# A change to a kernel

A Trainium2 kernel in Tile. Each change is traced through the code before it is run; then its result is given, and at the end why.

## The inputs

From the reference program:

~~~python
D_MODEL = 1024
BATCH = 1
SEQ = 1024
DEPTH = 1
PLE_DIM = 256
N_HEADS = 8
N_KV = 2
HPG = N_HEADS // N_KV
HEAD_DIM = 64
ROT_DIM = HEAD_DIM // 4
ROPE_THETA = 500000.0
CMP_BLOCK = 32
CMP_STRIDE = 16
CMP_HIDDEN = 128
SEL_BLOCK = 64
SEL_TOPK = 16
WINDOW = 512
Q_BLOCK = 128
CONV_CH = 512
CONV_WIDTH = 31
FFN_DIM = 2816
FFN_CONV_WIDTH = 3
EPS = 1e-6
NEG = -1e30
FORCED_SCORE = 1e6
ATT_W = N_HEADS * HEAD_DIM
KV_W = N_KV * HEAD_DIM
IN_COLS = ATT_W + 6 * KV_W + 3 * N_HEADS + 2 * CONV_CH + 2 * D_MODEL
kernel_name = "hybrid_nsa_conformer_convffn_block"
_first_inputs = setup_inputs
_narrow_inputs = setup_inputs
~~~

The reference program's inputs, by name, type and shape:

~~~text
x: float32 [1, 1024, 1024]
p: float32 [1, 1, 1024, 256]
positions: int32 [1, 1024]
norm_mix_g: float32 [1, 1024]
w_in: float32 [1, 1024, 4376]
pe_k: float32 [1, 32, 64]
pe_v: float32 [1, 32, 64]
cmp_k_w1: float32 [1, 2048, 128]
cmp_k_w2: float32 [1, 128, 64]
cmp_v_w1: float32 [1, 2048, 128]
cmp_v_w2: float32 [1, 128, 64]
conv_dw_w: float32 [1, 31, 1, 512]
conv_dw_b: float32 [1, 512]
conv_ln_g: float32 [1, 512]
conv_ln_b: float32 [1, 512]
w_a: float32 [1, 512, 1024]
w_b: float32 [1, 512, 1024]
w_o: float32 [1, 1024, 1024]
norm_ffn_g: float32 [1, 1024]
w_up: float32 [1, 1024, 5632]
ffn_dw_w: float32 [1, 3, 1, 5632]
ffn_dw_b: float32 [1, 5632]
w_down: float32 [1, 2816, 1024]
norm_ple_g: float32 [1, 1024]
w_ple_gate: float32 [1, 1024, 1024]
w_ple_proj: float32 [1, 256, 1024]
norm_final_g: float32 [1024]
~~~

## The kernel

This version passes the check below. Parts that the changes do not touch are left out, as marked.

~~~python
from contextlib import ExitStack
import numpy as np
import concourse.bass as bass
import concourse.tile as tile
from concourse import mybir
from concourse._compat import with_exitstack
F32 = mybir.dt.float32
F32R = mybir.dt.float32r
BF16 = mybir.dt.bfloat16
I32 = mybir.dt.int32
AF = mybir.ActivationFunctionType
OP = mybir.AluOpType
AX = mybir.AxisListType
P = 128
T = 1024
D = 1024
KD = D // P
NCH = T // P
FFN = 2816
NF = FFN // P
CONV_CH = 512
CONV_W = 31
NEG = -1e30
EPS = 1e-6
N_CMP = 63
FG = 2
C_Q, C_KC, C_VC, C_SEL, C_WIN, C_GLU, C_GA, C_GB = 0, 512, 640, 768, 1024, 1304, 2328, 3352
O_GMIX, O_GFFN, O_GPLE, O_GFIN = 0, 8, 16, 24
O_CW = 32
O_CB = O_CW + 4 * CONV_W
O_LG = O_CB + 4
# ... lines 32 to 36 left out
N_PAR = O_PEV + 16
# ... lines 38 to 41 left out
PI_1 = 6.28125
PI_2 = 2029.0 / 2.0 ** 20
PI_3 = TWO_PI - PI_1 - PI_2
@with_exitstack
def block_kernel(ctx, tc, xT, pT, pos, par_d, w_in, ck1, ck2, cv1, cv2, w_a, w_b, w_o, w_up, w_down,
                 w_pg, w_pp, outT):
# ... lines 48 to 54 stand in the diff
        return sb.tile(shape, dt, name=f"{tag}_{count[0]}", tag=tag, bufs=BUFS.get(tag, 1))
    PB = {}
    psum = [None, None]
    def psum_banks(**banks):
        if psum[0] is not None:
            psum[0].__exit__(None, None, None)
        psum[0] = tc.tile_pool(name="ps", bufs=1, space=bass.MemoryType.PSUM, reuse_waits="tile")
        psum[1] = psum[0].__enter__()
        PB.clear()
        PB.update(banks)
    def ps(tag, shape):
        count[0] += 1
        return psum[1].tile(shape, F32, name=f"ps{tag}_{count[0]}", tag="ps" + tag, bufs=PB[tag])
    psum_banks(A=2, PT=2, O=1, F=1)
    def f(ap):
        return ap.bitcast(F32)
    def split_w(raw, shape, hi_tag="wh", lo_tag="wl"):
        hi = t(hi_tag, shape, F32R)
        lo = t(lo_tag, shape, F32R)
        nc.scalar.activation(hi, raw, AF.Copy)
        nc.gpsimd.tensor_tensor(lo, raw, f(hi), op=OP.subtract)
        return hi, lo
    def load_w(src, shape, hi_tag="wh", lo_tag="wl", raw_tag="raw"):
        raw = t(raw_tag, shape)
        nc.sync.dma_start(raw, src)
        return split_w(raw, shape, hi_tag, lo_tag)
    def mm3(out, lh, ll, rh, rl, start, stop):
        nc.tensor.matmul(out, lh, rh, start=start, stop=False)
        nc.tensor.matmul(out, lh, rl, start=False, stop=False)
        nc.tensor.matmul(out, ll, rh, start=False, stop=stop)
    def wcols(w, c0, n, k0=0, k1=KD):
        return w[k0 * P:k1 * P, c0:c0 + n].rearrange("(k p) c -> p k c", p=P)
    par = sb.tile([P, N_PAR], F32, name="par")
    nc.sync.dma_start(par, par_d)
    ident = sb.tile([P, P], F32, name="ident")
    nc.gpsimd.memset(ident, 0.0)
    nc.gpsimd.affine_select(out=ident, in_=ident, pattern=[[-1, P]], compare_op=OP.not_equal, fill=1.0,
                            base=0, channel_multiplier=1)
    ones = sb.tile([P, 1], F32, name="ones")
    nc.vector.memset(ones, 1.0)
    Rs = sb.tile([P, T], F32, name="Rs")
    rT = sb.tile([P, NCH], F32, name="rT")
# ... lines 97 to 106 stand in the diff
            pr = ps("PT", [P, 512])
            for c in range(4):
# ... lines 109 to 150 stand in the diff
    nc.gpsimd.affine_select(out=valid, in_=valid, pattern=[[0, 1]], compare_op=OP.is_ge, fill=0.0,
                            base=-31, channel_multiplier=1)
    NP = NCH + 1
    posi = sb.tile([P, NP], I32, name="posi")
    nc.vector.memset(posi, 0)
    nc.sync.dma_start(posi[:, 0:NCH], bass.AP(tensor=pos.tensor, offset=pos.offset, ap=[[1, P], [P, NCH]]))
    nc.sync.dma_start(posi[0:N_CMP, NCH:NP],
# ... lines 158 to 164 stand in the diff
    cosT = sb.tile([P, NP, 8], F32, name="cosT")
    sinT = sb.tile([P, NP, 8], F32, name="sinT")
    ang = tg[:, 16:16 + NP * 8].rearrange("p (c i) -> p c i", i=8)
    kk = tg[:, 128:128 + NP * 8].rearrange("p (c i) -> p c i", i=8)
    nc.vector.tensor_tensor(ang, posf[:, :, None].to_broadcast([P, NP, 8]),
                            inv[:, None, :].to_broadcast([P, NP, 8]), op=OP.mult)
    nc.vector.tensor_scalar(kk, ang, 1.0 / TWO_PI, MAGIC, op0=OP.mult, op1=OP.add)
    nc.vector.tensor_scalar(kk, kk, -MAGIC, None, op0=OP.add)
    for cst in (PI_1, PI_2, PI_3):
        nc.vector.scalar_tensor_tensor(ang, kk, -cst, ang, op0=OP.mult, op1=OP.add)
    PIF = 3.1415925
    nc.vector.tensor_scalar(ang, ang, PIF, -PIF, op0=OP.min, op1=OP.max)
    nc.scalar.activation(sinT, ang, AF.Sin)
    nc.vector.tensor_scalar(ang, ang, TWO_PI / 4, None, op0=OP.add)
    nc.vector.tensor_scalar(kk, ang, PIF, -TWO_PI, op0=OP.is_gt, op1=OP.mult)
    nc.vector.tensor_tensor(ang, ang, kk, op=OP.add)
    nc.vector.tensor_scalar(ang, ang, PIF, -PIF, op0=OP.min, op1=OP.max)
# ... lines 182 to 188 stand in the diff
            if len(shape) == 4:
                return a.rearrange("p (a b c) -> p a b c", b=shape[2], c=shape[3])
            if len(shape) == 3:
                return a.rearrange("p (a b) -> p a b", b=shape[2])
            return a
        tm = [vw(a) for a in tm]
        lo = (slice(None),) * (len(shape) - 1) + (slice(0, 8),)
        hi = (slice(None),) * (len(shape) - 1) + (slice(8, 16),)
        x1, x2 = v[lo], v[hi]
        e = nc.vector
        e.tensor_tensor(tm[0], x1, cos, op=OP.mult)
        e.tensor_tensor(tm[1], x2, sin, op=OP.mult)
        e.tensor_tensor(tm[2], x2, cos, op=OP.mult)
        e.tensor_tensor(tm[3], x1, sin, op=OP.mult)
        e.tensor_tensor(x1, tm[0], tm[1], op=OP.subtract)
        e.tensor_tensor(x2, tm[2], tm[3], op=OP.add)
    def z_tile(wh, wl, o=0):
        pz = ps("A", [P, T])
        for k in range(KD):
            for hf in range(2):
                s = slice(hf * 512, (hf + 1) * 512)
                mm3(pz[:, s], wh[:, k, o:o + P], wl[:, k, o:o + P], uh[k][:, s], ul[k][:, s],
                    k == 0, k == KD - 1)
        return pz
    pending = []
# ... lines 214 to 222 stand in the diff
        a = acc[j]
        w = cw[:, j, tap:tap + 1]
        if s == 0:
            nc.vector.tensor_scalar(a, y, w, par[:, O_CB + j:O_CB + j + 1], op0=OP.mult, op1=OP.add)
        else:
            nc.vector.scalar_tensor_tensor(a[:, s:], y[:, :T - s], w, a[:, s:], op0=OP.mult, op1=OP.add)
    def start_conv(j, y):
        acc[j] = t("H", [P, T])
        conv_tap(j, y, CONV_W - 1)
    for j in range(4):
        wa = w_first if j == 0 else load_w(wcols(w_in, C_GLU + j * P, P), [P, KD, P])
# ... lines 234 to 251 stand in the diff
        st = []
        def one(c):
            n = nt[c // 2][:, c % 2, :]
            pt = ps("PT", [P, CONV_CH])
            for j in range(4):
                cc = hf * 4 + c
                nc.tensor.transpose(pt[:, j * P:(j + 1) * P], acc[j][:, cc * P:(cc + 1) * P], ident)
            nc.scalar.activation(n, pt, AF.Copy)
# ... lines 260 to 263 left out
            rs = t("lrs", [P, 1])
            nc.vector.tensor_scalar(rs, mv[:, 1:2], EPS, None, op0=OP.add)
            nc.gpsimd.tensor_tensor(rs, rs, mhalf[:, 0:1], op=OP.pow)
            nc.vector.tensor_scalar(n, n, mv[:, 0:1], rs, op0=OP.subtract, op1=OP.mult)
        def back(j):
# ... lines 269 to 278 stand in the diff
        for c in range(4):
            pending.append(lambda c=c: one(c))
        for j in range(4):
            pending.append(lambda j=j: back(j))
    ln_half(0)
    ln_half(1)
    ga_d = dr.tile([D, T], F32, name="ga_d")
    gb_d = dr.tile([D, T], F32, name="gb_d")
    for j in range(KD):
        pz = z_tile(*load_w(wcols(w_in, C_GA + j * P, P), [P, KD, P]))
        g_t = t("Q", [P, T])
# ... lines 290 to 296 stand in the diff
        pz = z_tile(*load_w(wcols(w_in, col0, P), [P, KD, P]))
        zr = t("Q", [P, T])
        nc.vector.tensor_tensor(zr, pz, Rs, op=OP.mult)
        zv = zr.rearrange("p (m two) -> p two m", two=2)
        x32 = t("Q", [P, 2, 512])
        for pr in range(2):
            for g in range(2):
                nc.scalar.activation(x32[pr * 64:(pr + 1) * 64, g, :], zv[g * 64:(g + 1) * 64, pr, :], AF.Copy)
        xh, xl = split_w(x32, [P, 2, 512], "M", "M")
        w1v = w1.rearrange("(j p) h -> p j h", p=P)
        kt = t("K", [P, 1024])
        pacc = kt[:, 0:128]
        h1 = kt[:, 128:254].rearrange("p (n g) -> p n g", g=2)
        s = kt[:, 256:382].rearrange("p (n g) -> p n g", g=2)
        w2t = kt[:, 384:448]
        kv = kt[0:64, 512:640].rearrange("p (g d) -> p g d", d=64)
        kd = kt[0:64, 640:896].rearrange("p (g a d) -> p g a d", a=2, d=64)
        phid = ps("O", [P, N_CMP, 2])
# ... lines 315 to 320 stand in the diff
                if jj == 0:
# ... lines 322 to 328 stand in the diff
                    return x[:, :, jj:jj + 8 * (N_CMP - 1) + 1:8].rearrange("p g n -> p n g")
                mm3(phid, hi[:, j, :], lo[:, j, :], mv(xh), mv(xl), jj == 0, jj == 15)
        pbias = ps("F", [P, 1])
        nc.tensor.matmul(pbias, pacc, ones, start=True, stop=True)
        bias = t("cbias", [P, 1])
        nc.vector.tensor_copy(bias, pbias)
        nc.scalar.activation(h1, phid, AF.Identity, bias=bias)
        nc.vector.tensor_tensor(s, h1, h1, op=OP.mult)
        nc.vector.tensor_scalar(s, s, 0.044715, 1.0, op0=OP.mult, op1=OP.add)
        nc.vector.tensor_tensor(s, s, h1, op=OP.mult)
        nc.scalar.activation(s, s, AF.Tanh, scale=float(np.sqrt(2.0 / np.pi)))
        nc.vector.scalar_tensor_tensor(h1, s, 1.0, h1, op0=OP.add, op1=OP.mult)
        nc.sync.dma_start(w2t, w2)
        po = ps("F", [64, 2, 64])
# ... lines 343 to 345 left out
        nc.scalar.activation(kv[0:N_CMP], po[0:N_CMP], AF.Copy, scale=0.5)
        if is_k:
            rope(kv[:, :, 0:16], cosT[0:64, NCH:NP, :].to_broadcast([64, 2, 8]),
                 sinT[0:64, NCH:NP, :].to_broadcast([64, 2, 8]), [64, 2, 8])
            pk = ps("F", [P, 2, 64])
            nc.vector.tensor_copy(kd, kv[:, :, None, :].to_broadcast([64, 2, 2, 64]))
            for g in range(2):
                nc.tensor.transpose(pk[:, g, :], kd[:, g].rearrange("p a d -> p (a d)"), ident[0:64, 0:64])
            nc.scalar.activation(kcmp, pk, AF.Copy)
            nc.vector.tensor_tensor(kcmp[64:P], pk[64:P], f(kcmp[64:P]), op=OP.subtract)
        else:
# ... lines 357 to 365 stand in the diff
        for c in range(NCH):
            pz = ps("F" if c % 2 else "O", [P, n])
            for k in range(KD):
                wh, wl = hs[k // 4]
# ... lines 370 to 376 stand in the diff
        for g in range(2):
            kst[br, g] = t("K", [P, T], F32R)
        def evac(c, pz):
            z = zt[c // 4]
            nc.scalar.activation(z[:, c % 4, :], pz[:, 0:256], AF.Copy, scale=rT[:, c:c + 1])
            if n > 256:
                nc.scalar.activation(gates[:, c, :], pz[:, 256:n], AF.Tanh, scale=rTh[:, c:c + 1])
# ... lines 384 to 386 left out
            kview = z[:, :, 0:P].rearrange("p c (g d) -> p c g d", d=64)[:, :, :, 0:16]
            cs = slice(h4 * 4, h4 * 4 + 4)
            rope(kview, cosT[:, cs, None, :].to_broadcast([P, 4, 2, 8]),
                 sinT[:, cs, None, :].to_broadcast([P, 4, 2, 8]), [P, 4, 2, 8])
            vst[br, h4] = v = t("V", [P, 4, 2, P], F32R)
# ... lines 392 to 404 stand in the diff
        token_cols(c0, n, tags, evac)
    kv_branch("win", C_WIN, 280, ("wh", "wl"))
    kv_branch("sel", C_SEL, 256, ("Q", "PT"))
    nc.vector.tensor_scalar(gates, gates, 0.5, 0.5, op0=OP.mult, op1=OP.add)
    q_d = dr.tile([2, T, 256], F32, name="q_d")
    for g in range(2):
        def evac_q(c, pz, g=g):
            z = t("M", [P, 4, 64])
            nc.scalar.activation(z, pz, AF.Copy, scale=rTs[:, c:c + 1])
            rope(z[:, :, 0:16], cosT[:, c, None, :].to_broadcast([P, 4, 8]),
                 sinT[:, c, None, :].to_broadcast([P, 4, 8]), [P, 4, 8])
# ... lines 416 to 549 stand in the diff
    for j in range(4):
        cr = t("M", [P, T])
        nc.sync.dma_start(cr, c_d[j * P:(j + 1) * P, :])
        hi, lo = t("U", [P, T], F32R), t("U", [P, T], F32R)
        nc.scalar.activation(hi, cr, AF.Copy, scale=0.5)
        nc.vector.scalar_tensor_tensor(lo, cr, 0.5, f(hi), op0=OP.mult, op1=OP.subtract)
        ch.append(hi)
        cl.append(lo)
    def half_k(wd, j, xh, xl, w):
        pz = ps("A", [P, T])
        o = (j % 2) * P
        for k in range(4):
            for hf in range(2):
                s = slice(hf * 512, (hf + 1) * 512)
                mm3(pz[:, s], w[0][:, k, o:o + P], w[1][:, k, o:o + P], xh[k][:, s], xl[k][:, s], k == 0, k == 3)
        return pz
    for j in range(KD):
        if j % 2 == 0:
            w = load_w(wcols(w_b, j * P, 256, 0, 4), [P, 4, 256])
        pz = half_k(w_b, j, ch, cl, w)
        g_t = t("M", [P, T])
        nc.sync.dma_start(g_t, gb_d[j * P:(j + 1) * P, :])
        b = t("U", [P, T])
        nc.vector.scalar_tensor_tensor(b, g_t, 1.0, pz, op0=OP.add, op1=OP.mult)
        tb.append(b)
    oh, ol = [], []
    for k in range(4):
        hi, lo = t("K", [P, T], F32R), t("V", [P, T], F32R)
        nc.scalar.activation(hi, oT[k], AF.Copy)
# ... lines 579 to 585 stand in the diff
            w = load_w(wcols(w_a, j * P, 256, 0, 4), [P, 4, 256])
        pz = half_k(w_a, j, oh, ol, w)
        g_t = t("M", [P, T])
        nc.sync.dma_start(g_t, ga_d[j * P:(j + 1) * P, :])
        nc.vector.scalar_tensor_tensor(g_t, g_t, 1.0, pz, op0=OP.add, op1=OP.mult)
        nc.gpsimd.tensor_tensor(g_t, g_t, tb[j], op=OP.add)
        hi, lo = t(mtags[2 * j], [P, T], F32R), t(mtags[2 * j + 1], [P, T], F32R)
        nc.scalar.activation(hi, g_t, AF.Copy, scale=0.5)
        nc.vector.scalar_tensor_tensor(lo, g_t, 0.5, f(hi), op0=OP.mult, op1=OP.subtract)
        mh.append(hi)
        ml.append(lo)
# ... lines 597 to 603 stand in the diff
        nc.sync.dma_start(ht, xT[j * P:(j + 1) * P, :])
        pz = ps("A", [P, T])
        for k in range(KD):
            for hf in range(2):
                s = slice(hf * 512, (hf + 1) * 512)
                mm3(pz[:, s], w[0][:, k, :], w[1][:, k, :], mh[k][:, s], ml[k][:, s], k == 0, k == KD - 1)
# ... lines 610 to 616 stand in the diff
    def up_tile(cc):
        w = load_w(wcols(w_up, cc * P, P), [P, KD, P])
        pz = ps("A", [P, T])
        for k in range(KD):
            for hf in range(2):
                s = slice(hf * 512, (hf + 1) * 512)
                mm3(pz[:, s], w[0][:, k, :], w[1][:, k, :], vh[k][:, s], vl[k][:, s], k == 0, k == KD - 1)
        zr = t("U", [P, T])
        nc.vector.tensor_tensor(zr, pz, Rs, op=OP.mult)
        a = t("U", [P, T])
        fw = par[:, O_FW + 3 * cc:O_FW + 3 * cc + 3]
        nc.scalar.activation(a, zr, AF.Identity, scale=fw[:, 2:3], bias=par[:, O_FB + cc:O_FB + cc + 1])
# ... lines 629 to 642 stand in the diff
    def down_group(cs, fs):
        ws = [load_w(w_down[c * P:(c + 1) * P, :], [P, D], "Q", "PT") for c in cs]
        for j in range(KD):
            for hf in range(2):
                s = slice(hf * 512, (hf + 1) * 512)
                pd = ps("O" if hf else "PT", [P, 512])
                for i in range(len(cs)):
                    js = slice(j * P, (j + 1) * P)
                    mm3(pd, ws[i][0][:, js], ws[i][1][:, js], fs[i][0][:, s], fs[i][1][:, s], i == 0,
                        i == len(cs) - 1)
                nc.vector.tensor_tensor(h[j][:, s], h[j][:, s], pd, op=OP.add)
# ... lines 654 to 660 stand in the diff
    down_group(*prev)
    ph, pl = [], []
# ... lines 663 to 680 stand in the diff
        w = load_w(wcols(w_pg, j * P, P), [P, KD, P])
        pz = ps("A", [P, T])
        for k in range(KD):
            for hf in range(2):
                s = slice(hf * 512, (hf + 1) * 512)
                mm3(pz[:, s], w[0][:, k, :], w[1][:, k, :], vh[k][:, s], vl[k][:, s], k == 0, k == KD - 1)
        g_t = t("U", [P, T])
        nc.vector.tensor_tensor(g_t, pz, Rs, op=OP.mult)
        nc.scalar.activation(g_t, g_t, AF.Tanh, scale=0.5)
        for hf in range(2):
            s = slice(hf * 512, (hf + 1) * 512)
            pp = ps("O" if hf else "PT", [P, 512])
            o = (j % 4) * P
            for k in range(2):
# ... lines 695 to 706 stand in the diff
        nc.vector.scalar_tensor_tensor(h[j], h[j], par[:, O_GFIN + j:O_GFIN + j + 1], Rs, op0=OP.mult,
                                       op1=OP.mult)
        nc.sync.dma_start(outT[j * P:(j + 1) * P, :], h[j])
def kernel(x, p, positions, norm_mix_g, w_in, pe_k, pe_v, cmp_k_w1, cmp_k_w2, cmp_v_w1, cmp_v_w2, conv_dw_w,
           conv_dw_b, conv_ln_g, conv_ln_b, w_a, w_b, w_o, norm_ffn_g, w_up, ffn_dw_w, ffn_dw_b, w_down,
# ... lines 712 to 714 left out
    def cols(v):
# ... lines 716 to 719 left out
    packed = np.concatenate([
        cols(norm_mix_g[0]), cols(norm_ffn_g[0]), cols(norm_ple_g[0]), cols(norm_final_g),
        taps(conv_dw_w[0], CONV_W), cols(conv_dw_b[0]), cols(conv_ln_g[0]), cols(conv_ln_b[0]),
        taps(ffn_dw_w[0], 3), cols(ffn_dw_b[0]), cols(pe_k[0]), cols(pe_v[0])], axis=1)
    ins = [("xT", np.asarray(x)[0].T), ("pT", np.asarray(p)[0, 0].T), ("pos", np.asarray(positions)[0]),
           ("par", packed), ("w_in", w_in[0]), ("ck1", cmp_k_w1[0]), ("ck2", cmp_k_w2[0]),
# ... lines 726 to 729 left out
    for name, a in ins:
        a = np.ascontiguousarray(a)
        arrays[f"in_{name}"] = a
        args.append(nc.dram_tensor(f"in_{name}", a.shape, mybir.dt.from_np(a.dtype), kind="ExternalInput").ap())
    args.append(nc.dram_tensor("outT", (D, T), F32, kind="ExternalOutput").ap())
# ... lines 735 to 738 left out
~~~

## The check

Each version is built for the chip and then run in the instruction-level simulator with its race detector on. The run must end, and the outputs must be finite and agree with the reference within bounds. A version can fail by a data race, a semaphore race, a deadlock, NaN or inf, wrong values, a read of memory that it has not written, or a refusal by the build. The simulator fills memory that was never written with NaN and refuses most reads of bytes that still belong to an earlier tile. Tile gives a tile its slot at its first write; tiles of one tag take their slots in the order in which the code first writes them, while other ready work may be reordered; a deadlock over slots is found when the kernel is built.

## Change 1, to the kernel above

~~~diff
--- before.py
+++ after.py
@@ -48,7 +48,7 @@
     nc = tc.nc
     sb = ctx.enter_context(tc.tile_pool(name="sb", bufs=1))
     dr = ctx.enter_context(tc.tile_pool(name="dr", bufs=1, space=bass.MemoryType.DRAM))
-    BUFS = {"U": 16, "K": 4, "V": 4, "P": 6, "Q": 2, "PT": 2, "H": 4, "M": 4, "raw": 2, "wh": 2, "wl": 2}
+    BUFS = {"sums": 3, "nm": 4, "rr": 3, "U": 16, "K": 4, "V": 4, "PS": 4, "PW": 4, "Q": 2, "PT": 2, "H": 4, "M": 4, "raw": 2, "wh": 2, "wl": 2}
     count = [0]
     def t(tag, shape, dt=F32):
         count[0] += 1
@@ -97,10 +97,11 @@
     rTs = sb.tile([P, NCH], F32, name="rTs")
     mhalf = sb.tile([P, NCH], F32, name="mhalf")
     nc.vector.memset(mhalf, -0.5)
+    HALF = [slice(0, 512), slice(512, 1024)]
     def rstd(sq):
         pt = ps("F", [P, NCH])
         for c in range(NCH):
-            nc.tensor.matmul(pt[:, c:c + 1], sq[:, c * P:(c + 1) * P], ones, start=True, stop=True)
+            nc.tensor.matmul(pt[:, c:c + 1], sq[c // 4][:, (c % 4) * P:(c % 4 + 1) * P], ones, start=True, stop=True)
         nc.vector.tensor_scalar(rT, pt, 1.0 / D, EPS, op0=OP.mult, op1=OP.add)
         nc.gpsimd.tensor_tensor(rT, rT, mhalf, op=OP.pow)
         for hf in range(2):
@@ -109,42 +110,51 @@
                 cc = hf * 4 + c
                 nc.tensor.matmul(pr[:, c * P:(c + 1) * P], rT[:, cc:cc + 1].to_broadcast([P, P]), ident,
                                  start=True, stop=True)
-            nc.scalar.activation(Rs[:, hf * 512:(hf + 1) * 512], pr, AF.Copy)
-    def stream_in(j, src, goff, uh, ul, sq, tag="U"):
+            nc.scalar.activation(Rs[:, HALF[hf]], pr, AF.Copy)
+    def split_gain(j, src, goff, uh, ul):
         g = par[:, goff + j:goff + j + 1]
         nc.scalar.activation(uh, src, AF.Copy, scale=g)
         nc.vector.scalar_tensor_tensor(ul, src, g, f(uh), op0=OP.mult, op1=OP.subtract)
-        if j == 0:
-            nc.scalar.activation(sq, src, AF.Square)
-        else:
-            s = t(tag, [P, T])
-            nc.scalar.activation(s, src, AF.Square)
-            nc.gpsimd.tensor_tensor(sq, sq, s, op=OP.add)
+    def new_sq():
+        return [t("PW", [P, 512]) for _ in range(2)]
+    def add_sq(j, src, sq, eng):
+        for hf in range(2):
+            if j == 0:
+                nc.scalar.activation(sq[hf], src[:, HALF[hf]], AF.Square)
+            else:
+                s = t("PW", [P, 512])
+                nc.scalar.activation(s, src[:, HALF[hf]], AF.Square)
+                eng.tensor_tensor(sq[hf], sq[hf], s, op=OP.add)
     uh = [t("U", [P, T], F32R) for _ in range(KD)]
     ul = [t("U", [P, T], F32R) for _ in range(KD)]
-    sq = t("PT", [P, T])
+    sq = new_sq()
+    xts = []
     w_first = load_w(wcols(w_in, C_GLU, P), [P, KD, P])
     for k in range(KD):
         xt = t("H" if k < 4 else "M", [P, T])
         nc.sync.dma_start(xt, xT[k * P:(k + 1) * P, :])
-        stream_in(k, xt, O_GMIX, uh[k], ul[k], sq, "PT")
+        split_gain(k, xt, O_GMIX, uh[k], ul[k])
+        xts.append(xt)
+    for k in range(KD):
+        add_sq(k, xts[k], sq, nc.vector)
     rstd(sq)
     nc.vector.tensor_scalar(rTs, rT, 0.125, None, op0=OP.mult)
     rTh = sb.tile([P, NCH], F32, name="rTh")
     nc.vector.tensor_scalar(rTh, rT, 0.5, None, op0=OP.mult)
-    scr = t("P", [P, T])
-    msk = sb.tile([P, 9, P], BF16, name="msk")
+    scr = t("Q", [P, T])
+    msk = sb.tile([P, 6, P], BF16, name="msk")
     nc.gpsimd.memset(scr, 0.0)
     nc.gpsimd.affine_select(out=scr[:, 0:P], in_=scr[:, 0:P], pattern=[[-1, P]], compare_op=OP.is_ge,
                             fill=NEG, base=0, channel_multiplier=1)
     nc.gpsimd.affine_select(out=scr[:, P:2 * P], in_=scr[:, P:2 * P], pattern=[[1, P]],
                             compare_op=OP.is_gt, fill=NEG, base=0, channel_multiplier=-1)
-    cms = scr[:, 512:1024].rearrange("p (c n) -> p c n", n=64)
-    nc.gpsimd.affine_select(out=cms, in_=cms, pattern=[[P, NCH], [-16, 64]], compare_op=OP.is_ge,
-                            fill=NEG, base=-31, channel_multiplier=1)
+    cms = scr[:, 512:632]
+    nc.gpsimd.affine_select(out=cms, in_=cms, pattern=[[-16, 120]], compare_op=OP.is_ge, fill=NEG,
+                            base=16 * 56 - 31, channel_multiplier=1)
     nc.vector.memset(msk, 0.0)
-    nc.vector.tensor_copy(msk[:, 7:9, :], scr[:, 0:2 * P].rearrange("p (a b) -> p a b", b=P))
-    cmask = sb.tile([P, NCH, 64], BF16, name="cmask")
+    nc.vector.tensor_copy(msk[:, 5, :], scr[:, 0:P])
+    nc.vector.tensor_copy(msk[:, 0, :], scr[:, P:2 * P])
+    cmask = sb.tile([P, 120], BF16, name="cmask")
     nc.vector.tensor_copy(cmask, cms)
     valid = sb.tile([P, 1], F32, name="valid")
     nc.gpsimd.memset(valid, 1.0)
@@ -158,7 +168,7 @@
                       bass.AP(tensor=pos.tensor, offset=pos.offset + 31, ap=[[16, N_CMP], [1, 1]]))
     posf = sb.tile([P, NP], F32, name="posf")
     nc.vector.tensor_copy(posf, posi)
-    tg = t("P", [P, 256])
+    tg = t("PW", [P, 256])
     inv = tg[:, 0:8]
     for i in range(8):
         nc.vector.memset(inv[:, i:i + 1], INV_FREQ[i])
@@ -182,7 +192,7 @@
     nc.scalar.activation(cosT, ang, AF.Sin)
     def rope(v, cos, sin, shape):
         n = int(np.prod(shape[1:]))
-        tm = t("P", [P, 4, 64])
+        tm = t("PW", [P, 4, 64])
         tm = [tm[:, i, :] for i in range(4)]
         def vw(a):
             a = a[:shape[0], :n]
@@ -214,9 +224,8 @@
     def bg(n):
         for _ in range(min(n, len(pending))):
             pending.pop(0)()
-    cw = sb.tile([P, 4, CONV_W], F32, name="cw")
-    nc.vector.tensor_scalar(cw, par[:, O_CW:O_CW + 4 * CONV_W].rearrange("p (j k) -> p j k", k=CONV_W), 0.5,
-                            None, op0=OP.mult)
+    nc.vector.tensor_scalar(par[:, O_CW:O_CB], par[:, O_CW:O_CB], 0.5, None, op0=OP.mult)
+    cw = par[:, O_CW:O_CB].rearrange("p (j k) -> p j k", k=CONV_W)
     acc = [None] * 4
     def conv_tap(j, y, tap):
         s = CONV_W - 1 - tap
@@ -234,18 +243,16 @@
         pa = z_tile(*wa)
         ya = t("Q", [P, T])
         nc.vector.tensor_tensor(ya, pa, Rs, op=OP.mult)
-        bg(4)
         wb = load_w(wcols(w_in, C_GLU + 512 + j * P, P), [P, KD, P])
         pb = z_tile(*wb)
         yb = t("Q", [P, T])
         nc.vector.tensor_tensor(yb, pb, Rs, op=OP.mult)
         nc.scalar.activation(yb, yb, AF.Tanh, scale=0.5)
-        y = t("P", [P, T])
+        y = t("PS", [P, T])
         nc.vector.scalar_tensor_tensor(y, yb, 1.0, ya, op0=OP.add, op1=OP.mult)
         pending.append(lambda j=j, y=y: start_conv(j, y))
         for tap in range(CONV_W - 2, -1, -1):
             pending.append(lambda j=j, y=y, tap=tap: conv_tap(j, y, tap))
-        bg(4)
     c_d = dr.tile([CONV_CH, T], F32, name="c_d")
     def ln_half(hf):
         nt = [t("PT", [P, 2, CONV_CH]) for _ in range(2)]
@@ -269,10 +276,10 @@
             pt = ps("PT", [P, 512])
             for c in range(4):
                 nc.tensor.transpose(pt[:, c * P:(c + 1) * P], nt[c // 2][:, c % 2, j * P:(j + 1) * P], ident)
-            v = t("P", [P, 512])
+            v = t("PW", [P, 512])
             nc.scalar.activation(v, pt, AF.Identity, scale=par[:, O_LG + j:O_LG + j + 1],
                                  bias=par[:, O_LB + j:O_LB + j + 1])
-            th = t("P", [P, 512])
+            th = t("PW", [P, 512])
             nc.scalar.activation(th, v, AF.Tanh, scale=0.5)
             nc.vector.scalar_tensor_tensor(v, th, 1.0, v, op0=OP.add, op1=OP.mult)
             nc.sync.dma_start(c_d[j * P:(j + 1) * P, hf * 512:(hf + 1) * 512], v)
@@ -290,7 +297,6 @@
         nc.vector.tensor_tensor(g_t, pz, Rs, op=OP.mult)
         nc.scalar.activation(g_t, g_t, AF.Tanh, scale=0.5)
         nc.sync.dma_start(ga_d[j * P:(j + 1) * P, :], g_t)
-        bg(6)
     kcmp = sb.tile([P, 2, 64], F32R, name="kcmp")
     vcmp = sb.tile([64, 2, P], F32R, name="vcmp")
     def compress(col0, w1, w2, ope, is_k):
@@ -315,6 +321,7 @@
         for h8 in range(2):
             raw = t("raw", [P, 8, P])
             nc.sync.dma_start(raw, w1v[:, h8 * 8:(h8 + 1) * 8, :])
+            hi, lo = split_w(raw, [P, 8, P], "V", "V")
             for j in range(8):
                 jj = h8 * 8 + j
                 pe = par[:, ope + jj:ope + jj + 1]
@@ -322,7 +329,6 @@
                     nc.vector.tensor_scalar(pacc, raw[:, j, :], pe, None, op0=OP.mult)
                 else:
                     nc.vector.scalar_tensor_tensor(pacc, raw[:, j, :], pe, pacc, op0=OP.mult, op1=OP.add)
-            hi, lo = split_w(raw, [P, 8, P])
             for j in range(8):
                 jj = h8 * 8 + j
                 def mv(x):
@@ -357,9 +363,7 @@
             nc.scalar.activation(vcmp[:, :, 0:64], kv, AF.Copy)
             nc.vector.tensor_tensor(vcmp[:, :, 64:P], kv, f(vcmp[:, :, 0:64]), op=OP.subtract)
     compress(C_KC, ck1, ck2, O_PEK, True)
-    bg(8)
     compress(C_VC, cv1, cv2, O_PEV, False)
-    bg(8)
     gates = sb.tile([P, NCH, 24], F32, name="gates")
     def token_cols(c0, n, tags, evac):
         hs = [load_w(wcols(w_in, c0, n, h * 4, h * 4 + 4), [P, 4, n], *tags) for h in range(2)]
@@ -370,7 +374,6 @@
                 cs = slice(c * P, (c + 1) * P)
                 mm3(pz, uh[k][:, cs], ul[k][:, cs], wh[:, k % 4, :], wl[:, k % 4, :], k == 0, k == KD - 1)
             evac(c, pz)
-            bg(1)
     kst, vst = {}, {}
     def kv_branch(br, c0, n, tags):
         zt = [t("M", [P, 4, 256]) for _ in range(2)]
@@ -392,13 +395,13 @@
             vz = z[:, :, P:256].rearrange("p c (g d) -> p c g d", d=64)
             nc.scalar.activation(v[:, :, :, 0:64], vz, AF.Copy)
             nc.gpsimd.tensor_tensor(v[:, :, :, 64:P], vz, f(v[:, :, :, 0:64]), op=OP.subtract)
-            kd = t("P", [P, 4, 2, 2, 64])
-            for a in range(2):
-                nc.scalar.activation(kd[:, :, :, a, :], z[:, :, 0:P].rearrange("p c (g d) -> p c g d", d=64), AF.Copy)
             for g in range(2):
+                kd = t("PW", [P, 4, 2, 64])
+                for a in range(2):
+                    nc.scalar.activation(kd[:, :, a, :], z[:, :, g * 64:(g + 1) * 64], AF.Copy)
                 pk = ps("PT", [P, 512])
                 for i in range(4):
-                    nc.tensor.transpose(pk[:, i * P:(i + 1) * P], kd[:, i, g].rearrange("p a d -> p (a d)"), ident)
+                    nc.tensor.transpose(pk[:, i * P:(i + 1) * P], kd[:, i].rearrange("p a d -> p (a d)"), ident)
                 dst = kst[br, g][:, h4 * 512:(h4 + 1) * 512]
                 nc.scalar.activation(dst, pk, AF.Copy)
                 nc.vector.tensor_tensor(dst[64:P], pk[64:P], f(dst[64:P]), op=OP.subtract)
@@ -416,134 +419,223 @@
             nc.sync.dma_start(q_d[g, c * P:(c + 1) * P, :], z)
         token_cols(C_Q + g * 256, 256, (("wh", "wl"), ("Q", "PT"))[g], evac_q)
     bg(len(pending))
-    psum_banks(S=3, PT=3, O=1, F=1)
+    psum_banks(S=2, PT=3, O=2, F=1)
     nc.vector.tensor_scalar(gates[:, 0, 0:8], gates[:, 0, 0:8], valid, None, op0=OP.mult)
     oT = [t("H", [P, T]) for _ in range(4)]
-    def gb_half(j, hf, w):
-        pz = ps("F", [P, 512])
-        s = slice(hf * 512, (hf + 1) * 512)
-        for k in range(KD):
-            mm3(pz, w[0][:, k, :], w[1][:, k, :], uh[k][:, s], ul[k][:, s], k == 0, k == KD - 1)
-        g_t = t("M", [P, 512])
-        nc.vector.tensor_tensor(g_t, pz, Rs[:, s], op=OP.mult)
-        nc.scalar.activation(g_t, g_t, AF.Tanh, scale=0.5)
-        nc.sync.dma_start(gb_d[j * P:(j + 1) * P, s], g_t)
-    def attend(c, g):
+    jobs = [(c, g, pair) for c in range(NCH) for g in range(2) for pair in range(2)]
+    quota = [20, 18, 15, 12, 9, 8, 8, 6]
+    delayed = {}
+    clock = [0]
+    def later(n, fn):
+        delayed.setdefault(clock[0] + n, []).append(fn)
+    def tick():
+        for fn in delayed.pop(clock[0], []):
+            fn()
+        clock[0] += 1
+    def gate_matmuls():
+        nxt = load_w(wcols(w_in, C_GB, P), [P, KD, P])
+        for j in range(KD):
+            w = nxt
+            for hf in range(2):
+                if hf == 0 and j + 1 < KD:
+                    jn = C_GB + (j + 1) * P
+                    nxt = load_w(wcols(w_in, jn, P), [P, KD, P])
+                pz = ps("F", [P, 512])
+                s = slice(hf * 512, (hf + 1) * 512)
+                for k in range(KD):
+                    for i, (wa, ua) in enumerate(((w[0], uh), (w[0], ul), (w[1], uh))):
+                        nc.tensor.matmul(pz, wa[:, k, :], ua[k][:, s], start=k == 0 and i == 0,
+                                         stop=k == KD - 1 and i == 2)
+                        if not (k == KD - 1 and i == 2):
+                            yield
+                def out(j=j, s=s, pz=pz):
+                    g_t = t("M", [P, 512])
+                    nc.vector.tensor_tensor(g_t, pz, Rs[:, s], op=OP.mult)
+                    def out2():
+                        nc.scalar.activation(g_t, g_t, AF.Tanh, scale=0.5)
+                        nc.sync.dma_start(gb_d[j * P:(j + 1) * P, s], g_t)
+                    later(1, out2)
+                out()
+                yield
+    filler = gate_matmuls()
+    def blocks_of(br, c):
+        lo = 0 if br == "sel" or c < 4 else c - 4
+        return list(range(lo, c + 1))
+    def runs_of(br, c):
+        bl = blocks_of(br, c)
+        n = len(bl)
+        if br == "win" and n == 5:
+            return [(bl[0], 2, 0, 0), (bl[2], 3, 2 * P, 3)]
+        if n <= 4:
+            return [(bl[0], n, 0, 6 - n)]
+        n0 = (n + 1) // 2
+        return [(bl[0], n0, 0, 1), (bl[n0], n - n0, n0 * P, 6 - n + n0)]
+    Qs, probs, pOs, pcs = {}, {}, {}, {}
+    mrow = msk.rearrange("p a b -> p (a b)")
+    def q_load(c, g):
         qr = t("M", [P, 4, 2, 64])
         qv = q_d[g, c * P:(c + 1) * P, :].rearrange("p (h d) -> p h d", d=64)
         for a in range(2):
             nc.sync.dma_start(qr[:, :, a, :], qv)
+        Qs[c, g] = qr
+    def q_prep(c, g):
+        qr = Qs[c, g]
         pq = ps("PT", [P, 4, P])
         for h in range(4):
             nc.tensor.transpose(pq[:, h, :], qr[:, h].rearrange("p a d -> p (a d)"), ident)
-        Q = t("Q", [P, 4, 2, P], F32R)
+        Q = Qs[c, g] = t("Q", [P, 4, 2, P], F32R)
         nc.scalar.activation(Q[:, :, 0, :], pq, AF.Copy)
         nc.vector.tensor_tensor(Q[:, :, 1, :], pq, f(Q[:, :, 0, :]), op=OP.subtract)
-        probs = {}
-        def blocks_of(br):
-            if br == "sel" or c < 4:
-                return list(range(c + 1))
-            return [c - 3, c - 2, c - 1, c, c - 4]
-        def branch(br, b, pair):
-            K = kst[br, g]
-            blocks = blocks_of(br)
-            W = len(blocks) * P
-            m0 = (8 - W // P) if (br == "sel" or c < 4) else 4
-            mrow = msk.rearrange("p a b -> p (a b)")[:, m0 * P:m0 * P + W]
-            runs = []
-            for i in blocks:
-                if runs and runs[-1][0] + runs[-1][1] == i and runs[-1][1] < 4:
-                    runs[-1][1] += 1
-                else:
-                    runs.append([i, 1])
-            sums = t("sums", [P, 2])
+    def score_steps(c, g, pair):
+        steps = []
+        for b, br in ((1, "sel"), (2, "win")):
+            runs = runs_of(br, c)
+            W = len(blocks_of(br, c)) * P
+            st = {}
+            def step(a, r, br=br, b=b, runs=runs, W=W, st=st):
+                Q, K = Qs[c, g], kst[br, g]
+                h = 2 * pair + a
+                if r == 0:
+                    if a == 0:
+                        st["sums"] = t("sums", [P, 2])
+                    st["p"] = probs[c, g, br, h] = t("PS", [P, T]) if br == "sel" else t("PW", [P, 640])
+                    st["nm"] = t("nm", [P, 2])
+                p, nm, sums = st["p"], st["nm"], st["sums"]
+                i0, n, o, m0 = runs[r]
+                pS = ps("S", [P, 512])
+                for v in range(2):
+                    nc.tensor.matmul(pS[:, :n * P], Q[:, h, v, :], K[:, i0 * P:(i0 + n) * P], start=v == 0,
+                                     stop=v == 1)
+                nc.vector.tensor_tensor_reduce(out=p[:, o:o + n * P], in0=pS[:, :n * P],
+                                               in1=mrow[:, m0 * P:(m0 + n) * P], scale=-1.0,
+                                               scalar=nm[:, 0:1] if r else 3e38, op0=OP.add, op1=OP.min,
+                                               accum_out=nm[:, r:r + 1])
+                if r + 1 < len(runs):
+                    return
+                def ex():
+                    nc.scalar.activation(p[:, :W], p[:, :W], AF.Exp, bias=nm[:, r:r + 1], scale=-1.0,
+                                         accum_out=sums[:, a:a + 1])
+                later(1, ex)
+                if a == 1:
+                    def norm():
+                        rr = t("rr", [P, 2])
+                        nc.vector.reciprocal(rr, sums)
+                        for x in range(2):
+                            y = probs[c, g, br, 2 * pair + x]
+                            i = b * 8 + g * 4 + 2 * pair + x
+                            nc.gpsimd.tensor_scalar(y[:, :W], y[:, :W], rr[:, x:x + 1], gates[:, c, i:i + 1],
+                                                    op0=OP.mult, op1=OP.mult)
+                    later(2, norm)
             for a in range(2):
-                h = 2 * pair + a
-                p = t("P", [P, T])
-                nm = t("nm", [P, 2])
-                o = 0
-                for r, (i0, n) in enumerate(runs):
-                    pS = ps("S", [P, 512])
-                    for v in range(2):
-                        nc.tensor.matmul(pS[:, :n * P], Q[:, h, v, :], K[:, i0 * P:(i0 + n) * P],
-                                         start=v == 0, stop=v == 1)
-                    nc.vector.tensor_tensor_reduce(out=p[:, o:o + n * P], in0=pS[:, :n * P],
-                                                   in1=mrow[:, o:o + n * P], scale=-1.0,
-                                                   scalar=nm[:, 0:1] if r else 3e38,
-                                                   op0=OP.add, op1=OP.min, accum_out=nm[:, r:r + 1])
-                    o += n * P
-                nc.scalar.activation(p[:, :W], p[:, :W], AF.Exp, bias=nm[:, r:r + 1], scale=-1.0,
-                                     accum_out=sums[:, a:a + 1])
-                probs[br, h] = p
-            rr = t("rr", [P, 2])
-            nc.vector.reciprocal(rr, sums)
-            for a in range(2):
-                p = probs[br, 2 * pair + a]
-                i = b * 8 + g * 4 + 2 * pair + a
-                nc.gpsimd.tensor_scalar(p[:, :W], p[:, :W], rr[:, a:a + 1], gates[:, c, i:i + 1], op0=OP.mult,
-                                        op1=OP.mult)
-        def cmp_branch():
-            pS = ps("PT", [P, 4, 64])
-            for h in range(4):
-                for v in range(2):
-                    nc.tensor.matmul(pS[:, h, :], Q[:, h, v, :], kcmp[:, g, :], start=v == 0, stop=v == 1)
-            p = t("M", [P, 4, 64])
-            nm = t("nmc", [P, 4])
-            sums = t("sumc", [P, 4])
-            nc.vector.tensor_tensor(p, pS, cmask[:, c, None, :].to_broadcast([P, 4, 64]), op=OP.add)
-            nc.vector.tensor_reduce(nm, p, AX.X, OP.max)
-            nc.gpsimd.tensor_tensor(p, p, nm[:, :, None].to_broadcast([P, 4, 64]), op=OP.subtract)
+                for r in range(len(runs)):
+                    steps.append(lambda a=a, r=r, step=step: step(a, r))
+        return steps
+    def cmp_scores(c, g):
+        Q = Qs[c, g]
+        pS = ps("S", [P, 4, 64])
+        for h in range(4):
+            for v in range(2):
+                nc.tensor.matmul(pS[:, h, :], Q[:, h, v, :], kcmp[:, g, :], start=v == 0, stop=v == 1)
+        p = pcs[c, g] = t("M", [P, 4, 64])
+        nm = t("nmc", [P, 4])
+        sums = t("sumc", [P, 4])
+        nc.vector.tensor_tensor(p, pS, cmask[:, None, 56 - 8 * c:120 - 8 * c].to_broadcast([P, 4, 64]), op=OP.add)
+        nc.vector.tensor_reduce(nm, p, AX.X, OP.max)
+        nc.gpsimd.tensor_tensor(p, p, nm[:, :, None].to_broadcast([P, 4, 64]), op=OP.subtract)
+        def b1():
             nc.scalar.activation(p, p, AF.Exp)
+        def b2():
             nc.vector.tensor_reduce(sums, p, AX.X, OP.add)
             rr = t("rrc", [P, 4])
             nc.vector.reciprocal(rr, sums)
             for h in range(4):
                 nc.gpsimd.tensor_scalar(p[:, h, :], p[:, h, :], rr[:, h:h + 1],
                                         gates[:, c, g * 4 + h:g * 4 + h + 1], op0=OP.mult, op1=OP.mult)
-            return p
-        pc = cmp_branch()
-        pO = ps("O", [P, 4, P])
+        later(1, b1)
+        later(2, b2)
+    def cmp_out(c, g):
+        pc = pcs[c, g]
         pT_ = ps("PT", [P, 4, P])
         for h in range(4):
             nc.tensor.transpose(pT_[0:64, h, :], pc[:, h, :], ident)
         pt = t("PT", [P, 2, 4, P], F32R)
         nc.scalar.activation(pt[0:64, 0], pT_[0:64], AF.Copy)
         nc.vector.tensor_tensor(pt[0:64, 1], pT_[0:64], f(pt[0:64, 0]), op=OP.subtract)
-        for a in range(2):
-            nc.tensor.matmul(pO, vcmp[:, g, :], pt[0:64, a], start=a == 0, stop=False, skip_group_check=True)
-        for pair in range(2):
-            branch("sel", 1, pair)
-            branch("win", 2, pair)
-            todo = [(br, i, kb) for br in ("sel", "win") for i, kb in enumerate(blocks_of(br))]
-            cols = slice(2 * pair, 2 * pair + 2)
-            for n in range(0, len(todo), 2):
-                two = todo[n:n + 2]
-                m = len(two)
-                pT_ = ps("PT", [P, 2, 2, P])
-                for x, (br, i, kb) in enumerate(two):
-                    for a in range(2):
-                        nc.tensor.transpose(pT_[:, x, a, :], probs[br, 2 * pair + a][:, i * P:(i + 1) * P], ident)
-                pt = t("PT", [P, 2, 2, 2, P], F32R)
-                nc.scalar.activation(pt[:, 0, :m], pT_[:, :m], AF.Copy)
+        def pv():
+            pO = pOs[c, g] = ps("O", [P, 4, P])
+            for a in range(2):
+                nc.tensor.matmul(pO, vcmp[:, g, :], pt[0:64, a], start=a == 0, stop=False, skip_group_check=True)
+        later(1, pv)
+    def out_steps(c, g, pair):
+        todo = [(br, i, kb) for br in ("sel", "win") for i, kb in enumerate(blocks_of(br, c))]
+        cols = slice(2 * pair, 2 * pair + 2)
+        def step(n):
+            two = todo[n:n + 2]
+            m = len(two)
+            last = n + 2 >= len(todo)
+            pT_ = ps("PT", [P, 2, 2, P])
+            for x, (br, i, kb) in enumerate(two):
+                for a in range(2):
+                    nc.tensor.transpose(pT_[:, x, a, :], probs[c, g, br, 2 * pair + a][:, i * P:(i + 1) * P], ident)
+            pt = t("PT", [P, 2, 2, 2, P], F32R)
+            nc.scalar.activation(pt[:, 0, :m], pT_[:, :m], AF.Copy)
+            def rest():
                 nc.vector.tensor_tensor(pt[:, 1, :m], pT_[:, :m], f(pt[:, 0, :m]), op=OP.subtract)
+            def pv():
+                pO = pOs[c, g]
                 for x, (br, i, kb) in enumerate(two):
                     for a in range(2):
                         nc.tensor.matmul(pO[:, cols], vst[br, kb // 4][:, kb % 4, g, :], pt[:, a, x], start=False,
-                                         stop=n + x == len(todo) - 1 and a == 1, skip_group_check=True)
+                                         stop=last and x == m - 1 and a == 1, skip_group_check=True)
+                if last and pair == 1:
+                    later(1, lambda: flush(c, g))
+            later(1, pv)
+            return rest
+        return [lambda n=n: step(n) for n in range(0, len(todo), 2)]
+    def flush(c, g):
+        pO = pOs[c, g]
         tm = t("M", [64, 4, P])
         nc.scalar.activation(tm, pO[64:P], AF.Copy)
-        for par_ in range(2):
-            for hh in range(2):
-                h = 2 * hh + par_
-                nc.vector.tensor_tensor(oT[2 * g + hh][par_ * 64:(par_ + 1) * 64, c * P:(c + 1) * P],
-                                        pO[0:64, h, :], tm[:, h, :], op=OP.add)
-    steps = [(c, g) for c in range(NCH) for g in range(2)]
-    for n, (c, g) in enumerate(steps):
-        attend(c, g)
-        j, hf = divmod(n, 2)
-        if hf == 0:
-            w = load_w(wcols(w_in, C_GB + j * P, P), [P, KD, P])
-        gb_half(j, hf, w)
+        def add():
+            for par_ in range(2):
+                for hh in range(2):
+                    h = 2 * hh + par_
+                    nc.vector.tensor_tensor(oT[2 * g + hh][par_ * 64:(par_ + 1) * 64, c * P:(c + 1) * P],
+                                            pO[0:64, h, :], tm[:, h, :], op=OP.add)
+        later(1, add)
+    with tc.manual_schedule(engines={nc.tensor.engine, nc.scalar.engine, nc.vector.engine, nc.gpsimd.engine}):
+        q_load(0, 0)
+        q_load(0, 1)
+        q_prep(0, 0)
+        for i in range(-1, len(jobs)):
+            outs = out_steps(*jobs[i]) if i >= 0 else []
+            sc = score_steps(*jobs[i + 1]) if i + 1 < len(jobs) else []
+            n = max(len(outs) + (i >= 0 and jobs[i][2] == 0), len(sc), 4)
+            fill = quota[jobs[max(i, 0)][0]] if i >= 0 else 0
+            if i >= 0 and i + 1 == len(jobs):
+                fill = 400
+            for s in range(n):
+                rest = None
+                k = s - (n - len(outs))
+                if i >= 0 and s == 0 and jobs[i][2] == 0:
+                    cmp_out(*jobs[i][:2])
+                if 0 <= k < len(outs):
+                    rest = outs[k]()
+                if s < len(sc):
+                    sc[s]()
+                if rest is not None:
+                    rest()
+                if i + 1 < len(jobs) and s == n // 2 - 1 and jobs[i + 1][2] == 0:
+                    cmp_scores(*jobs[i + 1][:2])
+                if i + 2 < len(jobs) and s == n - 2 and jobs[i + 2][2] == 0:
+                    q_prep(*jobs[i + 2][:2])
+                if i + 4 < len(jobs) and s == n - 1 and jobs[i + 4][2] == 0:
+                    q_load(*jobs[i + 4][:2])
+                tick()
+                for _ in range(fill * (s + 1) // n - fill * s // n):
+                    next(filler, None)
+        while delayed:
+            tick()
     psum_banks(A=2, PT=2, O=1, F=1)
     tb = []
     ch, cl = [], []
@@ -579,7 +671,7 @@
         nc.vector.tensor_tensor(lo, oT[k], f(hi), op=OP.subtract)
         oh.append(hi)
         ol.append(lo)
-    mtags = ["P"] * 6 + ["Q"] * 2 + ["PT"] * 2 + ["U"] * 6
+    mtags = ["PS"] * 4 + ["Q"] * 2 + ["PT"] * 2 + ["U"] * 8
     mh, ml = [], []
     for j in range(KD):
         if j % 2 == 0:
@@ -597,7 +689,7 @@
     h = []
     vh, vl = [], []
     u2tags = ["K"] * 4 + ["V"] * 4 + ["U"] * 8
-    sq2 = t("U", [P, T])
+    sq2 = new_sq()
     for j in range(KD):
         w = load_w(wcols(w_o, j * P, P), [P, KD, P])
         ht = t("H" if j < 4 else "M", [P, T])
@@ -610,7 +702,8 @@
         nc.vector.tensor_tensor(ht, ht, pz, op=OP.add)
         h.append(ht)
         hi, lo = t(u2tags[2 * j], [P, T], F32R), t(u2tags[2 * j + 1], [P, T], F32R)
-        stream_in(j, ht, O_GFFN, hi, lo, sq2)
+        split_gain(j, ht, O_GFFN, hi, lo)
+        add_sq(j, ht, sq2, nc.gpsimd)
         vh.append(hi)
         vl.append(lo)
     rstd(sq2)
@@ -629,14 +722,14 @@
         nc.vector.scalar_tensor_tensor(a[:, 1:], zr[:, :T - 1], fw[:, 1:2], a[:, 1:], op0=OP.mult, op1=OP.add)
         nc.vector.scalar_tensor_tensor(a[:, 2:], zr[:, :T - 2], fw[:, 0:1], a[:, 2:], op0=OP.mult, op1=OP.add)
         return a
-    def up_pair(c):
+    def up_pair(c, tag):
         a = up_tile(c)
         g_t = up_tile(NF + c)
         th = t("U", [P, T])
         nc.scalar.activation(th, g_t, AF.Tanh, scale=0.5)
         nc.vector.scalar_tensor_tensor(a, th, 1.0, a, op0=OP.add, op1=OP.mult)
         nc.gpsimd.tensor_tensor(a, a, g_t, op=OP.mult)
-        hi, lo = t("P", [P, T], F32R), t("P", [P, T], F32R)
+        hi, lo = t(tag, [P, T], F32R), t(tag, [P, T], F32R)
         nc.scalar.activation(hi, a, AF.Copy, scale=0.5)
         nc.vector.scalar_tensor_tensor(lo, a, 0.5, f(hi), op0=OP.mult, op1=OP.subtract)
         return hi, lo
@@ -654,7 +747,7 @@
     prev = None
     for g0 in range(0, NF, FG):
         cs = list(range(g0, min(g0 + FG, NF)))
-        fs = [up_pair(c) for c in cs]
+        fs = [up_pair(c, "PS" if (g0 // FG) % 2 else "U") for c in cs]
         if prev is not None:
             down_group(*prev)
         prev = (cs, fs)
@@ -663,18 +756,19 @@
     for k in range(2):
         raw = t("raw", [P, T])
         nc.sync.dma_start(raw, pT[k * P:(k + 1) * P, :])
-        hi, lo = split_w(raw, [P, T], "P", "P")
+        hi, lo = split_w(raw, [P, T], "PS", "PS")
         ph.append(hi)
         pl.append(lo)
-    sq3 = t("U", [P, T])
+    sq3 = new_sq()
     vh, vl = [], []
     for j in range(KD):
         hi, lo = t(u2tags[2 * j], [P, T], F32R), t(u2tags[2 * j + 1], [P, T], F32R)
-        stream_in(j, h[j], O_GPLE, hi, lo, sq3)
+        split_gain(j, h[j], O_GPLE, hi, lo)
+        add_sq(j, h[j], sq3, nc.gpsimd)
         vh.append(hi)
         vl.append(lo)
     rstd(sq3)
-    sq4 = t("U", [P, T])
+    sq4 = new_sq()
     for j in range(KD):
         if j % 4 == 0:
             wp = load_w(wcols(w_pp, j * P, 512, 0, 2), [P, 2, 512], "Q", "PT")
@@ -695,12 +789,7 @@
                 mm3(pp, wp[0][:, k, o:o + P], wp[1][:, k, o:o + P], ph[k][:, s], pl[k][:, s], k == 0, k == 1)
             nc.vector.scalar_tensor_tensor(g_t[:, s], g_t[:, s], 1.0, pp, op0=OP.add, op1=OP.mult)
         nc.vector.scalar_tensor_tensor(h[j], g_t, 0.5, h[j], op0=OP.mult, op1=OP.add)
-        if j == 0:
-            nc.scalar.activation(sq4, h[j], AF.Square)
-        else:
-            s_ = t("U", [P, T])
-            nc.scalar.activation(s_, h[j], AF.Square)
-            nc.gpsimd.tensor_tensor(sq4, sq4, s_, op=OP.add)
+        add_sq(j, h[j], sq4, nc.vector)
     rstd(sq4)
     psum[0].__exit__(None, None, None)
     for j in range(KD):
~~~

### Trace

1. The hunks in order.
   - BUFS: "P": 6 goes; PS 4, PW 4, sums 3, nm 4, rr 3 come.
   - `rstd`, `split_gain`, `new_sq`, `add_sq`: the square sum becomes two [P,512] PW tiles.
   - Mask setup: `scr` moves to Q, `msk` shrinks to 6 blocks, `cmask` to 120 columns.
   - `tg` and rope's `tm` move to PW; `cw` becomes a view of `par`, scaled in place.
   - `y` moves to PS; the intermediate `bg` calls go; LN's `v`/`th` move to PW.
   - `compress`: the weight split moves to V,V, ahead of the pacc loop.
   - `kd` is per g, in PW.
   - Attention is rewritten as a pipeline under `manual_schedule`; PSUM becomes S2, PT3, O2, F1.
   - `mtags`, the sq2/sq3/sq4 sums, `up_pair` tags and `ph`/`pl` change.

2. Does SBUF still fit? Old P: 6×4096 = 24576. New: PS 4×4096 = 16384 and PW 4×2560 = 10240, sum 26624, so +2048. `cw` saves 512 padded, `msk` 2304→1536 saves 768, `cmask` 1024→256 padded saves 768. Small tags add (2+3+2)×32 = 224. Net +224.
   Total: U 65536; K, V, H, M 65536; PS 16384; PW 10240; Q, PT 16384; raw, wh, wl at 4×280×4 = 4480 each, ×6 = 26880; Rs 4096; par about 376×4 = 1504; ident 512; msk 1536; cmask 256; cos/sin 576; kcmp/vcmp 1536; gates 768. Running sum 211744. Eight small fixed tiles add 320, small tags about 544: 212608. The Trainium skill's SBUF page gives about 208 KiB usable on trn2, that is 212992. A few hundred bytes remain. The statistics tiles and the par width lie partly in left-out lines, so this is a close fit with some doubt.

3. PSUM: 2+3+2+1 = 8 banks, each tile at most 2 KiB. It fits exactly.

4. Square sums. `sq[hf]` occupies two PW slots and `s` rotates in the other two. Inputs use H×4 and M×4, so eight `xt` stay live until the second loop. `sq[c // 4]` with `(c % 4) * P` covers all 1024 columns. sq2, sq3 and sq4 each start after the previous `rstd` in program order.

5. Masks. Causal is block 5, window block 0. Win n=5: run (c-4, 2 blocks, m0=0) uses masks 0,1; run (c-2, 3, m0=3) uses 3,4,5. Sel n=5: n0=3 with masks 1..3, then 2 blocks with 4,5. n=8: 1..4, then 2..5. n=1: 5. All right. `cmask`: column x = n+56-8c gives -16n+128c-31+p, the old expression. c=7 slices 0:64 and c=0 slices 56:120, inside 120.

6. In-place `par`: only O_CW..O_CB is halved and the bias at O_CB is untouched. The LN parameters lie beyond it.

7. Removed `bg` calls: all conv work now runs at `bg(len(pending))`. Four `y` tiles fill the four PS slots, and no other PS tile comes before. `nt` (PT) is first written there, after the sel and q weights. V,V in `compress` holds two per half, released before `vst`. `kd` at 4·2·64 = 512 floats fits PW's 640, and its transpose order (a d) matches the old one.

8. Clock semantics. `later(1)` called inside step s is emitted at the end of step s+1; called from the filler, after the tick, it comes at the end of s+2. Could a transpose be emitted before `norm`? Win's last score is at s=len(sc)-1, its norm at the latest at the end of s=1 next. c=0: n=4, the single out step at s=3. c=2: outs start at s=1 with sel0, sel1; win first appears at s=2. c=7: start s=1, win from todo index 8, s=5. Last job: n=7, start s=0, win at s=4; its sel norm came at s=5 of the previous iteration. Norms always precede.

9. Does `pv` find `pOs[c, g]`? For pair 0, n ≥ len(outs)+1, so outs start at s≥1 and their pv is at the end of s≥2; the compressed pv, with start=True, is at the end of s=1. It is first in the bank. The PSUM page's rule that the first matmul of a group clears the written bits is met; later ones add onto all four heads' columns.

10. Compressed scores: `cmp_scores` at s=n//2-1, `b2` two ticks later, at most s=n-1 for n≥4. `cmp_out` follows at s=0 of the next iteration. `q_prep` is one iteration earlier still.

11. Slots under fixed order; a wait on a release that is emitted later would deadlock if that release depends on the waiting instruction or on work behind it in its queue.
    - PT (SBUF, 2): pt of step s is released by pv at the end of s+1; step s+2 needs it then. At s=0 of pair 0 only `cmp_out` writes, and the last out's pv comes at the end of s=0, before s=1's pt. Holds.
    - PS and PW: two tiles for job i plus two for i+1. Holds.
    - O (2): the old pO is read by `add` at the end of s=2; the new one is written at the end of s=1. Two suffice.
    - Q (2): q_prep for job k comes at iteration k-2; Q of k-4 was last read by scores at k-4.
    - S, F: DVE reads each tile in the step that fills it.
    - nm and sums: at most two live.
    - M (4): one qr, plus pc (odd i) or tm (even i), plus one g_t: three.

12. The last job sets fill to 400, about 57 nexts per step. Would several g_t then precede their `out2` and exhaust M? The generator yields 16×24 = 384. The quotas sum to 96, ×4 = 384; without the last job 378 are spent. Six remain, so one g_t is written; `next(filler, None)` absorbs the rest. The suspicion fails on that count.

13. Filler weights: the load for j+2 needs the wh slot of j, whose matmuls are all emitted before. `out()` reads pz before the next F tile's first matmul. Both orders run forward.

14. End phases. U: tb 8 + ch/cl 8 = 16; mh's eight U tiles replace ch/cl, then vh's eight replace tb. FFN group 0 puts fs in U: 8+4, leaving 4 for zr, a, g_t, th in group 1. Group 2's U tiles follow `down_group` of group 0. The last group, index 10, is U, so PS is free for ph/pl.

15. Operand legality: GpSimd touches only SBUF tiles (`p`, `sq`, `rr`). DVE reads PSUM with an SBUF mask. `manual_schedule` itself is not printed, so its fencing against surrounding code is not judged.

16. Weighing: no fault found on the printed lines. The riskiest new access is the two-slot PT rotation under fixed order, closed by `later(1, pv)` landing before step s+2. The residual risks are the tight SBUF sum and the unseen manual scheduler. The forecast is a pass.

Verdict before the run: it passes the check (chance of passing: 82 in 100).

### Result

The version passed the check.

## Why change 1 passed

A near version deadlocked:

~~~text
DeadlockException: Deadlock detected!
Tile H_1559_8031 (needed by I-8032, InstDMACopy from kernel.py::696) is waiting for a slot of tag 'H' of pool 'sb' (bufs=4); all of that tag's slots are held by H_354_3028, H_355_3029, H_356_3030, H_357_3031.
Tile raw_1466_7463 (needed by I-7464, InstDMACopy from kernel.py::79) is waiting for a slot of tag 'raw' of pool 'sb' (bufs=2); all of that tag's slots are held by raw_803_4731, raw_976_5431.
Tile psF_741_4479 (needed by I-4480, InstMatmult from kernel.py::447) is waiting for a slot of tag 'psF' of pool 'ps' (bufs=1); all of that tag's slots are held by psF_692_4276.
[cut]
~~~

From that version to this one:

~~~diff
--- before.py
+++ after.py
@@ -456,5 +456,5 @@
                         nc.sync.dma_start(gb_d[j * P:(j + 1) * P, s], g_t)
                     later(1, out2)
-                later(0, out)
+                out()
                 yield
     filler = gate_matmuls()
@@ -611,5 +611,5 @@
             outs = out_steps(*jobs[i]) if i >= 0 else []
             sc = score_steps(*jobs[i + 1]) if i + 1 < len(jobs) else []
-            n = max(len(outs), len(sc), 4)
+            n = max(len(outs) + (i >= 0 and jobs[i][2] == 0), len(sc), 4)
             fill = quota[jobs[max(i, 0)][0]] if i >= 0 else 0
             if i >= 0 and i + 1 == len(jobs):
@@ -626,5 +626,5 @@
                 if rest is not None:
                     rest()
-                if i + 1 < len(jobs) and s == n // 2 and jobs[i + 1][2] == 0:
+                if i + 1 < len(jobs) and s == n // 2 - 1 and jobs[i + 1][2] == 0:
                     cmp_scores(*jobs[i + 1][:2])
                 if i + 2 < len(jobs) and s == n - 2 and jobs[i + 2][2] == 0:
@@ -632,7 +632,7 @@
                 if i + 4 < len(jobs) and s == n - 1 and jobs[i + 4][2] == 0:
                     q_load(*jobs[i + 4][:2])
+                tick()
                 for _ in range(fill * (s + 1) // n - fill * s // n):
                     next(filler, None)
-                tick()
         while delayed:
             tick()
~~~

The tightest place is the two-slot `PT` rotation under fixed per-engine order. A `pt` slot is freed only by its `pv`, issued a tick later. In the passing kernel `n = max(len(outs) + (i >= 0 and jobs[i][2] == 0), len(sc), 4)` keeps `cmp_out` and `outs[0]` in different steps. Also, `tick()` issues `pv` before the filler matmuls.

The near version had neither. At c=3, pair 0, both lengths are 4, so `cmp_out` and `outs[0]` share s=0. At s=1 both `pt` tiles are still held. The scalar copy into `outs[1]`'s `pt` waits for a `pv` of that step's `tick()`. On the tensor queue, `pv` stands behind filler matmuls. Quotas 20, 18, 15 give 212 calls before this job. At three per step, call 216 ends a half at s=1 and 217 first writes the next `psF`. That write waits for `out`, which on the vector queue follows `rest()`, which waits for the scalar copy. The cycle closes.

The message names `psF_741_4479` waiting on `psF_692_4276`, likely the tenth and ninth halves; the `PT` link is not in the uncut part. The `H` and `raw` waits are likely downstream. By the code, `out()` alone would not break the cycle (not run). The deciding rule, slots waited for in fixed order, comes from the code and message.

On a chip. No chip run of this version is shown, and a pass in the simulator leaves that open.

The trace in hindsight. The forecast was right. Step 11 decided it: at s=0 of pair 0 only `cmp_out` writes `PT`, and each `pv` is issued before the step that needs its slot. Step 13 closed the `psF` side. Neither joined the two into the cross-queue cycle that the near version shows. The pass settles step 2's close space sum, which rested partly on left-out lines, and step 15's doubt about how `manual_schedule` meets the surrounding code, both for build and simulator only.

To carry over. When a hand-ordered pipeline mixes delayed work with filler on one queue, list per step the live tiles of each small tag, and check that no filler matmul waiting on a PSUM slot stands ahead of the instruction that frees another engine's slot, where the release of that PSUM slot itself waits for that other slot.
